# A change to a kernel

A Trainium2 kernel in raw Bass. Each change is traced through the code before it is run; then its result is given, and at the end why.

## The inputs

From the reference program:

~~~python
D_MODEL = 1024
BATCH = 1
SEQ = 512
DEPTH = 1
POOL_WINDOWS = (2, 4, 8, 16)
N_POOL_GROUPS = len(POOL_WINDOWS)
POOL_WIDTH = D_MODEL
POOL_GROUP = POOL_WIDTH // N_POOL_GROUPS
HEAD_DIM = 64
N_Q_HEADS = D_MODEL // HEAD_DIM
N_KV_HEADS = 2
GQA_GROUP = N_Q_HEADS // N_KV_HEADS
WINDOW = 128
BLOCK = 128
ROPE_DIM = HEAD_DIM // 4
ROPE_THETA = 500000.0
Q_WIDTH = N_Q_HEADS * HEAD_DIM
KV_WIDTH = N_KV_HEADS * HEAD_DIM
D_FF = 2816
CONV_WIDTH = 3
EPS = 1e-6
IN_WIDTH = POOL_WIDTH + Q_WIDTH + 2 * KV_WIDTH + 2 * D_MODEL
N_META = 16
GRID_W = 64
DN_HEADS = 4
DN_HEAD_DIM = 128
DN_WIDTH = DN_HEADS * DN_HEAD_DIM
DN_CHUNK = 64
CONV_W = 5
AT_Q_HEADS = 8
AT_KV_HEADS = 2
AT_HEAD_DIM = 64
AT_WIDTH = AT_Q_HEADS * AT_HEAD_DIM
AT_KV_WIDTH = AT_KV_HEADS * AT_HEAD_DIM
Q_BLOCK = 128
ROPE_THETA_2 = 10000.0
ROPE_AXIS_DIM = AT_HEAD_DIM // 2
D_FF_2 = 4 * D_MODEL
MIX_WIDTH = DN_WIDTH + AT_WIDTH
IN_COLS = 4 * DN_WIDTH + 4 * DN_HEADS + AT_WIDTH + 2 * AT_KV_WIDTH
def setup_inputs(seed=0):
    out = dict(first_inputs(seed))
    for name, value in second_inputs(seed + 1).items():
        if name != "x":
            out[name + "_2"] = value
    return out
def setup_inputs(seed=0):
    import zlib
    import numpy as np
    out = dict(_drawn_inputs(seed))
    spreads = {}
    factors = {'q_norm': 8.0,
     'k_norm': 8.0,
     'sinks': 53.69,
     'conv_b': 3.098,
     'dn_out_norm_2': 11.736,
     'q_norm_2': 24.29,
     'k_norm_2': 24.654,
     'norm_mix_pre_2': 2.869,
     'norm_mix_post_2': 4.116,
     'norm_mlp_pre_2': 15.132,
     'norm_mlp_post_2': 57.929}
    for name, (base, spread) in spreads.items():
        noise = np.random.default_rng([zlib.crc32(name.encode()), seed]).standard_normal(out[name].shape)
        drawn = base * np.exp(spread * noise) if base else spread * noise
        out[name] = __import__('jax').numpy.asarray(drawn.astype(out[name].dtype))
    for name, factor in factors.items():
        out[name] = (out[name] * factor).astype(out[name].dtype)
    return out
~~~

## The kernel

This version passes the check below. Parts that the changes do not touch are left out, as marked.

~~~python
from contextlib import ExitStack
import concourse.bass as bass
import numpy as np
from concourse import mybir
P = 128
F32 = mybir.dt.float32
F32R = mybir.dt.float32r
I32 = mybir.dt.int32
ALU = mybir.AluOpType
ACT = mybir.ActivationFunctionType
AX = mybir.AxisListType.X
T = 512
META = 16
L = META + T
HALF = L // 2
D = 1024
KT = D // P
# ... lines 18 to 23 left out
U_POOLIN = 0
U_KV = U_POOLIN + 8
U_Q = U_KV + 2
U_PM = U_Q + 8
U_GATE = U_PM + 2
# ... lines 29 to 43 left out
NV = 0
# ... lines 45 to 56 left out
def constants():
# ... lines 58 to 81 left out
    ang = np.zeros((P, L), np.float32)
# ... lines 83 to 86 left out
def wait(eng, sem, value):
    if isinstance(value, int) and value <= 0:
        return
    eng.wait_ge(sem, value)
# ... lines 91 to 96 left out
    def settle(self):
        self.eng.wait_ge(self.sem, self.base + self.n)
def build(nc, w_stream, w_ba, x_t, vec, cst, cst1, cst2, pos, out):
    ctx = ExitStack()
    with ctx:
# ... lines 102 to 105 left out
        ps = ctx.enter_context(nc.psum_tensor("ps", [P, 8, 512], F32))
        raw = [sb(f"raw{i}", [P, 8, P]) for i in range(2)]
        w_hi = [sb(f"w_hi{i}", [P, 8, P], F32R) for i in range(4)]
        w_lo = [sb(f"w_lo{i}", [P, 8, P], F32R) for i in range(4)]
        xT = sb("xT", [P, KT, L])
# ... lines 111 to 114 left out
        h_hi5, h_lo5 = (h[:].rearrange("p a b -> p (a b)")[:, 0:KT * T].rearrange("p (a b) -> p a b", b=T) for h in (h_hi, h_lo))
# ... lines 116 to 121 left out
        V = sb("V", [P, NV])
        ones = sb("ones", [P, P])
        AC = 23700
# ... lines 125 to 127 left out
        def vcol(name, i=0):
            return V[:, VOFF[name] + i:VOFF[name] + i + 1]
        class Area:
            def __init__(self, at=0):
                self.at = at
            def __call__(self, *shape):
                n = int(np.prod(shape))
# ... lines 135 to 139 left out
                if len(shape) == 3:
                    a = a.rearrange("p (a b c) -> p a b c", b=shape[1], c=shape[2])
                return a
# ... lines 143 to 148 stand in the diff
        mid = ar.at
        rope_c, rope_s = ar(T), ar(T)
        W0, W1 = ar(2, L), ar(2, L)
# ... lines 152 to 154 left out
        ang, nrd, ab = t1, t2, rinv
        posi = rs[:, 0, :].bitcast(I32)
        posf = rs[:, 1, :]
# ... lines 158 to 164 left out
        invf = band[:, 320:321]
# ... lines 166 to 168 left out
        n_rs = arena[:, AC - 5 * L:AC - 4 * L]
        n_ri = arena[:, AC - 6 * L:AC - 5 * L]
# ... lines 171 to 174 left out
        DQ, DK, DV = ar(4, L), ar(4, L), ar(4, L)
# ... lines 176 to 225 left out
        split_done = [sem(f"split_done{i}") for i in range(4)]
        unit_done = [sem(f"unit_done{i}") for i in range(4)]
        names = (
            "x_loaded0 x_loaded1 v_loaded c_loaded misc_loaded c2_loaded ba_loaded out_done "
# ... lines 230 to 236 stand in the diff
            "f_done x_pool t2_read k2_side k2_sqrt k2_dve kb2_done kb2_ready v2_turned v2_ready "
            "s2_ready mx2_ready e2_ready p2_ready pT2_ready pT2_copied o2_done o2_read att_hi att_ready "
            "pads_ready c_act dn_dve dn_c dn_sq dn_ss dn_sqrt dn_ready "
# ... lines 240 to 245 left out
        S = {n: sem(n) for n in names}
        ks_done, r_done, vn_done, vn_ready, s_done, st_ready, o_done, od_ready, kdt_ready = (
            [sem(f"{n}{d}") for d in range(2)] for n in
            ("ks_done", "r_done", "vn_done", "vn_ready", "s_done", "st_ready", "o_done", "od_ready", "kdt_ready"))
        def rounds(u, i=0):
            return u // 4 + i + 1
# ... lines 252 to 258 stand in the diff
            for i in range(min(first, n)):
                body(i)
            if n > first:
# ... lines 262 to 269 left out
        def q32(b):
            return slice(32 * b, 32 * b + 32)
        def half(d, second):
# ... lines 273 to 278 stand in the diff
        LEV_DVE = {"diag": 4, "N": 5, "AL": 6, "BE": 7, "Y": 15, "Y5": 16, "Y6": 20}
        def lev_pe(name, g):
            return LEV_PE[name] + g * (2 if name in ("Y5", "X5") else 1)
# ... lines 282 to 288 left out
        REAL = slice(META, L)
# ... lines 290 to 292 left out
        def _(sp):
            sp.dma_start(xT[:, 0:4, :], x_t[:, 0:4, :]).then_inc(S["x_loaded0"], 16)
            def load(i):
                for j in range(4):
                    if j >= 2:
                        sp.wait_ge(split_done[j - 2], i + 1)
                    elif not isinstance(i, int) or i > 0:
                        sp.wait_ge(split_done[j + 2], i)
                    sp.dma_start(raw[j % 2][:].rearrange("p a b -> p (a b)"),
                                 w_stream[ds(4 * i + j), :, :].rearrange("a p n -> p (a n)")
                                 ).then_inc(raw_ready[j % 2], 16)
# ... lines 304 to 310 stand in the diff
                    sp.dma_start(band[:], cst1).then_inc(S["misc_loaded"], 16)
                    sp.dma_start(posi, pos).then_inc(S["misc_loaded"], 16)
            N_FIRST = -(-U_AT2 // 4)
            rep(sp, N_FIRST, load)
            sp.wait_ge(S["h_ready"], 32)
            sp.dma_start(arena[:, p4 + 2 * L + 640:p4 + 4 * L + 640], cst2).then_inc(S["c2_loaded"], 16)
            sp.dma_start(wba32, w_ba).then_inc(S["ba_loaded"], 16)
            with sp.Fori(N_FIRST, N_UNITS // 4, 1) as i:
                load(i)
            for f in range(KT):
                if f % 2:
                    sp.wait_ge(S["x_ready"], 24 + f // 2 + 1)
                else:
                    sp.wait_ge(S["x_pool"], f // 2 + 1)
                sp.dma_start(out[:, f, :], xT[:, f, REAL]).then_inc(S["out_done"], 16)
            sp.wait_ge(S["out_done"], 16 * KT)
        @block.gpsimd
        def _(pool):
            def split(i):
                for j in range(4):
                    pool.wait_ge(raw_ready[j % 2], 16 * (2 * i + j // 2 + 1))
                    if not isinstance(i, int) or i > 0:
                        pool.wait_ge(unit_done[j], i)
                    pool.nop(nofuse=True)
                    pool.wait_ge(S["ones_ready"], 1)
                    pool.tensor_scalar(w_hi[j][:], raw[j % 2][:], 1.0, 1.0, ALU.mult, ALU.mult).then_inc(S["pool_step"], 1)
                    pool.wait_ge(S["pool_step"], 4 * i + j + 1)
                    pool.tensor_tensor(w_lo[j][:], raw[j % 2][:], w_hi[j][:], ALU.subtract).then_inc(split_done[j], 1)
# ... lines 339 to 370 left out
            for n, c, src in ((0, 0, BE), (1, 32, BE), (2, 0, AL), (3, 32, AL)):
                pool.wait_ge(S["x11_pool"], n + 1)
                m0 = 0 if n < 2 else 16
                pool.tensor_copy(X11[q32(n), :, c:c + 32], src[q32(n), m0:m0 + 16, :]).then_inc(S["x11_pool"], 1)
# ... lines 375 to 383 left out
            for st in range(NB):
                for d in range(2):
                    blk = blk_at(st, d)
                    wait(pool, s_done[d], 2 * st)
# ... lines 388 to 395 left out
            for f in range(0, KT, 2):
                pool.wait_ge(S["f2_ready"], f + 2)
                pool.tensor_tensor(xT[:, f, REAL], xT[:, f, REAL], arena[:, f * T:(f + 1) * T], ALU.add).then_inc(S["x_pool"], 1)
        @block.scalar
        def _(act):
            step = Steps(act, S["act_step"])
            def a(o, i, f, **kw):
                return nc.scalar.activation(o, i, f, **kw)
            def square(n, f, src, cols):
                wait(act, S["sq_used"], 8 * n + f - 1)
                a(n_sq[:, f % 2, 0:cols], src, ACT.Square).then_inc(S["sq_ready"], 1)
            def inverse_root(src, tmp, dst, scale, bias, done):
                step(a(tmp, src, ACT.Ln, scale=scale, bias=bias))
                step.settle()
                a(dst, tmp, ACT.Exp, scale=-0.5).then_inc(done, 1)
# ... lines 411 to 418 stand in the diff
            def first(x):
                return x[:, 0:T]
            def high(n, cols):
                dst = h_hi if cols.start == 0 else h_hi5
# ... lines 423 to 443 stand in the diff
                    act.wait_ge(S["rope_ready"], 4)
                a(sqb[:, t % 2, :], ps[:, n % 2, :], ACT.Square)
                a(qgb[:, t % 2, :], ps[:, n % 2, :], ACT.Copy, scale=gain).then_inc(S["tile_read"], 1)
            def qk_root(t):
                act.wait_ge(S["qk_side"], t + 1)
# ... lines 449 to 460 stand in the diff
                    a(vtok.rearrange("p a b -> p (a b)"), ps[:, 7, :], ACT.Copy).then_inc(S["v_ready"], 1)
                if t > 1:
                    qk_root(t - 1)
            qk_root(8)
# ... lines 465 to 473 stand in the diff
                    act.wait_ge(S["win_ready"], 4)
                if i < 8:
                    a(GA[:, i, :], ps[:, i % 2, :], ACT.Tanh, scale=0.5, bias=vcol("b_gate", 8 + i)).then_inc(S["tile_read"], 1)
                else:
                    wait(act, S["gp_done"], i - 9)
                    a(tg[:, i % 2, :], ps[:, i % 2, :], ACT.Tanh, scale=0.5, bias=vcol("b_gate", i - 8)).then_inc(S["tile_read"], 1)
# ... lines 480 to 486 stand in the diff
                b = 16 * (n % 2)
                for m in range(4):
                    a(s[:, m, :], s[:, m, :], ACT.Exp, bias=small[:, b + m:b + m + 1], accum_out=small[:, b + 8 + m:b + 9 + m])
                a(small[:, b + 12:b + 16], small[:, b + 4:b + 8], ACT.Exp).then_inc(S["exp_ready"], 1)
            def turned(n):
                act.wait_ge(S["pT_ready"], n + 1)
                wait(act, S["pv_done"], n)
                if n >= 4:
# ... lines 495 to 500 stand in the diff
                if n < 14:
                    exps(n + 2)
                    gate(n + 2)
            high(1, REAL)
            log_set()
            for f in range(KT - 1):
                act.wait_ge(S["x_ready"], f + 1)
                square(1, f, xT[:, f, REAL], T)
            product(act, U_OUT + 7)
            for f in range(KT):
                if f == 2:
                    act.wait_ge(S["x_ready"], KT)
                    square(1, KT - 1, xT[:, KT - 1, REAL], T)
                a(h_hi5[:, f, :], xT[:, f, REAL], ACT.Copy, scale=vcol("ffn_norm", f)).then_inc(S["hi_ready"], 1)
            root(1, ps[:, 7, :], first)
            def up(i):
                for h in range(2):
                    j = 2 * i + h
                    for e, dst in ((0, cg), (1, cv)):
                        q = 2 * h + e
                        act.wait_ge(S["up_scaled"], 4 * i + q + 1)
                        if isinstance(i, int):
                            wait(act, S["m1_ready"], j - 1)
                        else:
                            act.wait_ge(S["m1_ready"], 2 * i + (h - 1))
                        a(dst[:, h, :], ps[:, q, :], ACT.Identity, scale=V[:, ds(j + VOFF["conv_w"] + 2 * 2 * FT + e * FT)],
                          bias=V[:, ds(j + VOFF["conv_b"] + e * FT)]).then_inc(S["up_act"], 1)
# ... lines 528 to 530 left out
            def m_high(src, ready, tiles):
                def body(i):
                    act.wait_ge(S[ready], 4 if isinstance(i, int) and i == 0 else tiles)
                    for j in range(4):
                        k = 4 * i + j
                        if not isinstance(i, int) or i > 0:
                            act.wait_ge(unit_done[(us + j) % 4], ring_before(us, j, i))
                        a(g_hi[:, j, :], src[:, ds(k), :].rearrange("p a b -> p (a b)"), ACT.Copy).then_inc(S["ms_hi"], 1)
# ... lines 539 to 547 left out
            for j in range(2):
                act.wait_ge(unit_done[(us + j) % 4], ring_before(us, j, 5))
# ... lines 550 to 562 left out
            def k2_in(t, n, u, gain):
                product(act, u)
                wait(act, S["k2_side"], t - 1)
                if t == 1:
                    act.wait_ge(S["ba_split"], 3)
                wait(act, S["k2_dve"], t - 1)
                a(flat(sq2[t % 2]), two(n), ACT.Square)
                a(flat(val2[t % 2]), two(n), ACT.Copy, scale=gain).then_inc(S["t2_read"], 1)
# ... lines 571 to 751 left out
            def up2(i):
                for q in range(4):
                    act.wait_ge(S["relu_ready"], 4 * i + q + 1)
                    a(M2[:, ds(4 * i + q), :].rearrange("p a b -> p (a b)"), rb[:, q, :], ACT.Square).then_inc(S["m2_ready"], 1)
# ... lines 756 to 766 left out
        def _(pe):
            mm = nc.tensor.matmul
            def unit(u, i, work):
                pe.wait_ge(split_done[u % 4], rounds(u, i))
                last = work(w_hi[u % 4], w_lo[u % 4])
                last.then_inc(unit_done[u % 4], 1)
            def tile(u, i, dst, pieces=None):
                a_hi, a_lo = (h_hi, h_lo) if pieces else (h_hi5, h_lo5)
                def work(hi, lo):
                    for k in range(KT):
                        for n, (w, h) in enumerate(((hi, a_hi), (hi, a_lo), (lo, a_hi))):
                            for p, cols in enumerate(pieces or (slice(0, T),)):
                                last = mm(dst[p], w[:, k, :], h[:, k, cols], start=(k == 0 and n == 0),
                                          stop=(k == KT - 1 and n == 2))
                    return last
                unit(u, i, work)
            def tile_pair(u, n, dst, pieces=None, order=range(KT), ready=None):
                a_hi, a_lo = (h_hi, h_lo) if pieces else (h_hi5, h_lo5)
                for e in range(2):
                    pe.wait_ge(split_done[(u + e) % 4], rounds(u + e))
                for c, k in enumerate(order):
                    if ready:
                        pe.wait_ge(*ready(k))
                    else:
                        pe.wait_ge(S["h_ready"], parts_before(n) + k + 1)
                    for e in range(2):
                        hi, lo = w_hi[(u + e) % 4], w_lo[(u + e) % 4]
                        for m, (w, h) in enumerate(((hi, a_hi), (hi, a_lo), (lo, a_hi))):
                            for p, cols in enumerate(pieces or (slice(0, T),)):
                                last = mm(dst[e][p], w[:, k, :], h[:, k, cols], start=(c == 0 and m == 0),
                                          stop=(c == KT - 1 and m == 2))
                        if c == KT - 1:
                            last.then_inc(unit_done[(u + e) % 4], 1)
            def tile_group(u, n, count):
                for e in range(count):
                    pe.wait_ge(split_done[(u + e) % 4], rounds(u + e))
                for k in range(KT):
                    pe.wait_ge(S["h_ready"], parts_before(n) + k + 1)
                    for e in range(count):
                        hi, lo = w_hi[(u + e) % 4], w_lo[(u + e) % 4]
                        for m, (w, h) in enumerate(((hi, h_hi5), (hi, h_lo5), (lo, h_hi5))):
                            last = mm(ps[:, e, :], w[:, k, :], h[:, k, :], start=(k == 0 and m == 0), stop=(k == KT - 1 and m == 2))
                        if k == KT - 1:
                            last.then_inc(unit_done[(u + e) % 4], 1)
            def squares(n, f, dst, cols):
                pe.wait_ge(S["sq_ready"], 8 * n + f + 1)
                for p, c in enumerate(cols):
                    last = mm(dst[p], ones[:], n_sq[:, f % 2, c], start=(f == 0), stop=(f == KT - 1))
                last.then_inc(S["sq_used"], 1)
            def sum_all(n):
                pe.wait_ge(S["sq_used"], 8 * (n + 1))
# ... lines 818 to 843 stand in the diff
                    pe.wait_ge(S["tile_read"], 10)
# ... lines 845 to 852 stand in the diff
                pe.wait_ge(S["pg_ready"], 2 * k + 2)
                def work(hi, lo):
                    for g in range(2):
# ... lines 856 to 877 stand in the diff
                c = slice((blk - 1) * P, (blk + 1) * P) if blk else slice(0, P)
                for m in range(2):
                    o = 256 * m + (0 if blk else P)
                    for par in range(2):
                        K = KA if g == par else KB
                        r = slice(64 * par, 64 * par + 64)
                        last = mm(ps[:, 2 + par, o:256 * m + 256], Q[r, 4 * g + 2 * half + m, blk * P:(blk + 1) * P], K[r, c],
                                  start=True, stop=True)
                last.then_inc(S["s_ready"], 1)
            def turn(n):
                blk = n // 4
                pe.wait_ge(S["p_ready"], n + 1)
                wait(pe, S["pT_copied"], n)
# ... lines 891 to 895 left out
            def values(n):
                blk, g, half = n // 4, n // 2 % 2, n % 2
                pe.wait_ge(S["pT_copied"], n + 1)
                wait(pe, S["o_read"], n // 2 - 1)
                kbs = range(0 if blk else 1, 2)
                for kb in kbs:
                    for par in range(2):
                        last = mm(ps[64 * par:64 * par + 64, 6 + n // 2 % 2, 256 * half:256 * half + 256],
# ... lines 904 to 911 stand in the diff
                    scores(n + 2)
                values(n)
                if n < 14:
                    gate(n + 2)
            pe.wait_ge(S["o_read"], 8)
            pe.wait_ge(S["tile_read"], 34)
            tile_pair(U_OUT, 1, [[ps[:, 0, :]], [ps[:, 1, :]]])
# ... lines 919 to 922 left out
            def up(i):
                for q in range(4):
                    if isinstance(i, int) and q < 2:
                        if q == 0:
                            tile_pair(U_UP, 2, [[ps[:, 0, :]], [ps[:, 1, :]]])
                            sum_all(1)
                        continue
                    if isinstance(i, int):
                        wait(pe, S["up_read"], 4 * i + q - 3)
# ... lines 932 to 953 left out
            def down_last(u0, j0, n, beside=None):
                for e in range(2):
                    pe.wait_ge(split_done[(u0 + e) % 4], rounds(u0 + e))
                pe.wait_ge(S["ms_ready"], n)
                for f in range(KT):
                    for e in range(2):
                        hi, lo = w_hi[(u0 + e) % 4], w_lo[(u0 + e) % 4]
# ... lines 961 to 963 left out
                        if f == KT - 1 and e == 0:
                            last.then_inc(unit_done[u0 % 4], 1)
# ... lines 966 to 969 left out
                pe.nop(nofuse=True).then_inc(unit_done[(u0 + 1) % 4], 1)
# ... lines 971 to 978 left out
            def wide(n, u):
                wait(pe, S["t2_read"], n - 1)
# ... lines 981 to 1258 left out
            for f in range(1, KT):
                if f > 1:
                    wait(pe, S["sq_ready"], 24 + f - 1)
# ... lines 1262 to 1286 left out
        def _(dve):
            v = nc.vector
            step = Steps(dve, S["dve_step"])
            def parts(n, cols, normal, count=KT):
                w = cols.stop - cols.start
                hi, lo = (h_hi, h_lo) if cols.start == 0 else (h_hi5, h_lo5)
                def low(f):
                    dve.wait_ge(S["hi_ready"], parts_before(n) + f + 1)
                    v.tensor_tensor(lo[:, f, :], n_h[:, f % 2, 0:w], hi[:, f, :], ALU.subtract).then_inc(S["h_ready"], 1)
                for f in range(count):
                    if f >= 2:
                        dve.wait_ge(S["h_ready"], parts_before(n) + f - 1)
                    normal(f, n_h[:, f % 2, 0:w])
                    if f:
                        low(f - 1)
                low(count - 1)
            def gained(name, cols):
                w = cols.stop - cols.start
                def normal(f, dst):
                    v.scalar_tensor_tensor(out=dst, in0=xT[:, f, cols], scalar=vcol(name, f), in1=n_ri[:, 0:w],
                                           op0=ALU.mult, op1=ALU.mult).then_inc(S["hn_ready"], 1)
# ... lines 1308 to 1342 stand in the diff
                wait(dve, S["win_ready"], g)
                src, d = u2, 1
                for n in range(g + 1):
                    dst = (W0, W1)[n % 2]
                    lo = 2 * d - 1
                    step(v.tensor_tensor(dst[:, :, lo:L], src[:, :, lo:L], src[:, :, lo - d:L - d], ALU.add))
                    step.settle()
                    src, d = dst, 2 * d
                other = W1 if src is W0 else W0
                cnt = cnt16[:, 16 * g:16 * g + 16].unsqueeze(1).to_broadcast([P, 2, 16])
                step(v.tensor_tensor(other[:, :, 0:16], src[:, :, META:META + 16], cnt, ALU.mult))
                step.settle()
                step(v.tensor_tensor(u2[:, :, META:META + 16], other[:, :, 0:16], u2[:, :, META:META + 16], ALU.subtract))
                v.scalar_tensor_tensor(out=u2[:, :, META + 16:L], in0=src[:, :, META + 16:L], scalar=1.0 / d,
                                       in1=u2[:, :, META + 16:L], op0=ALU.mult, op1=ALU.subtract).then_inc(S["win_ready"], 1)
            def window_parts(g):
                dve.wait_ge(S["win_ready"], g + 1)
                if g >= 2:
                    product(dve, U_PM)
                s = slice(2 * (g % 2), 2 * (g % 2) + 2)
                x = U[:, 2 * g:2 * g + 2, REAL]
                step(v.tensor_copy(g_hi[:, s, :], x))
                step.settle()
                v.tensor_tensor(g_lo[:, s, :], x, g_hi[:, s, :], ALU.subtract).then_inc(S["pg_ready"], 1)
            def qk(t):
                out_ = KA if t == 0 else Q[:, t - 1, :]
                dve.wait_ge(S["tile_read"], (9 if t == 0 else t + 10))
                if t == 0:
                    dve.wait_ge(S["rope_ready"], 4)
                wait(dve, S["qk_dve"], t)
                step(v.stream_shuffle(t2, qgb[:, t % 2, :], ROT1))
                step(v.tensor_tensor(t1, qgb[:, t % 2, :], rope_c, ALU.mult))
                step.settle()
                step(v.tensor_tensor(t2, t2, rope_s, ALU.mult))
                step.settle()
                step(v.tensor_tensor(t1, t1, t2, ALU.add))
# ... lines 1379 to 1394 stand in the diff
                s = sm[n % 2][:, :, lo:256]
                dve.wait_ge(S["s_ready"], n + 1)
                wait(dve, S["pT_ready"], n - 1)
                m = band[:, lo:256].unsqueeze(1).to_broadcast([P, 4, 256 - lo])
                v.tensor_tensor(s, ps[:, 2:4, :].rearrange("p a (b c) -> p (a b) c", c=256)[:, :, lo:256], m, ALU.add
# ... lines 1400 to 1404 left out
                hs = V[:, s0:s0 + 8].rearrange("p (a b) -> p a b", b=4)[:, :, 2 * (n % 2):2 * (n % 2) + 2]
# ... lines 1406 to 1411 left out
                v.tensor_tensor(four(4), four(0), hs, ALU.add).then_inc(S["mx_ready"], 1)
            def normalise(n):
                b = 16 * (n % 2)
                lo = 0 if n >= 4 else P
                s = sm[n % 2][:, :, lo:256]
                dve.wait_ge(S["exp_ready"], n + 1)
                den = small[:, b + 8:b + 12]
                step(v.tensor_tensor(den, den, small[:, b + 12:b + 16], ALU.add))
# ... lines 1420 to 1422 left out
                v.tensor_tensor(s, s, den.unsqueeze(2).to_broadcast([P, 4, 256 - lo]), ALU.mult).then_inc(S["p_ready"], 1)
            def gate_pool(i):
                dve.wait_ge(S["tile_read"], 26 + i + 1)
                dve.wait_ge(S["pm_read"], 8)
                v.scalar_tensor_tensor(out=U[:, i, REAL], in0=tg[:, i % 2, :], scalar=1.0, in1=U[:, i, REAL],
                                       op0=ALU.add, op1=ALU.mult).then_inc(S["gp_done"], 1)
            def attn_out(n):
                blk, g = n // 4, n // 2 % 2
                dve.wait_ge(S["pv_done"], n + 1)
                dve.wait_ge(S["tile_read"], 18 + 4 * g + 4)
                ga = GA[:, 4 * g:4 * g + 4, blk * P:(blk + 1) * P]
                v.scalar_tensor_tensor(out=ga, in0=ga, scalar=1.0, in1=ps[:, 6 + n // 2 % 2, :].rearrange("p (a b) -> p a b", b=P),
                                       op0=ALU.add, op1=ALU.mult).then_inc(S["o_read"], 1)
            masked_max(0)
# ... lines 1437 to 1442 stand in the diff
                    normalise(n + 1)
                if n == 5:
                    attn_out(3)
                if n % 2 and n != 3:
                    attn_out(n)
                if 7 <= n < 15:
                    gate_pool(n - 7)
            def mixed(f, dst):
                if f == 0:
                    dve.wait_ge(S["gp_done"], 8)
                    dve.wait_ge(S["o_read"], 8)
                    dve.wait_ge(S["tile_read"], 34)
                v.scalar_tensor_tensor(out=dst, in0=GA[:, f, :], scalar=0.5, in1=U[:, f, REAL], op0=ALU.mult, op1=ALU.add
                                       ).then_inc(S["hn_ready"], 1)
            parts(1, REAL, mixed)
            def add_squares(n, f):
                if f == 0:
                    return
                dve.wait_ge(S["sq_ready"], 8 * n + f + 1)
                if f > 1:
# ... lines 1463 to 1472 stand in the diff
                if f:
                    add_squares(1, f - 1)
            for f in range(KT):
                low_of("ffn_norm", 2, f)
# ... lines 1477 to 1479 left out
            def up(i):
                for h in range(2):
                    j = 2 * i + h
                    for e, dst in ((0, cg), (1, cv)):
                        q = 2 * h + e
                        w = VOFF["conv_w"] + e * FT
                        if h == 0 and e == 0:
                            product(dve, U_UP, i)
                            v.tensor_tensor(ps[:, 0, :], ps[:, 0, :], n_ri[:, 0:T], ALU.mult).then_inc(S["up_scaled"], 1)
                        if q < 3:
                            product(dve, U_UP + q + 1, i)
                            v.tensor_tensor(ps[:, q + 1, :], ps[:, q + 1, :], n_ri[:, 0:T], ALU.mult).then_inc(S["up_scaled"], 1)
                        dve.wait_ge(S["up_act"], 4 * i + q + 1)
                        v.scalar_tensor_tensor(out=dst[:, h, 1:T], in0=ps[:, q, 0:T - 1], scalar=V[:, ds(j + (w + 2 * FT))],
                                               in1=dst[:, h, 1:T], op0=ALU.mult, op1=ALU.add).then_inc(S["dve_up"], 1)
                        dve.wait_ge(S["dve_up"], 4 * i + q + 1)
                        v.scalar_tensor_tensor(out=dst[:, h, 2:T], in0=ps[:, q, 0:T - 2], scalar=V[:, ds(j + w)],
                                               in1=dst[:, h, 2:T], op0=ALU.mult, op1=ALU.add).then_inc(S["up_read"], 1)
# ... lines 1498 to 1502 left out
            def m_low(src, n0, j, i):
                dve.wait_ge(S["ms_hi"], n0 + 4 * i + j + 1)
                v.tensor_tensor(g_lo[:, j, :], src[:, ds(4 * i + j), :].rearrange("p a b -> p (a b)"), g_hi[:, j, :],
                                ALU.subtract).then_inc(S["ms_ready"], 1)
# ... lines 1507 to 1517 left out
            for f in range(KT):
                dve.wait_ge(S["f_done"], f + 1)
                v.tensor_tensor(xT[:, f, REAL], xT[:, f, REAL], ps[:, f, :], ALU.add).then_inc(S["x_ready"], 1)
# ... lines 1521 to 1529 left out
            v.tensor_tensor(wba_lo[:, :, 0:16], wba32, wba_hi[:, :, 0:16], ALU.subtract).then_inc(S["ba_split"], 1)
# ... lines 1531 to 1533 left out
            for t in range(5):
                dve.wait_ge(S["t2_read"], 1 if t == 0 else t + 2)
                wait(dve, S["k2_dve"], t)
# ... lines 1537 to 1621 left out
            def conv_norm(d):
                dst = (DQ if d < 4 else DK)[:, d % 4, :]
# ... lines 1624 to 1656 left out
            for n in range(NB):
                for d in range(2):
                    sp = 3 - blk_at(n, d)
# ... lines 1660 to 1672 left out
            kk = ps[0:META, 0, 0:64].rearrange("p (a b) -> p a b", b=META)
# ... lines 1674 to 1844 left out
def kernel(**inputs):
# ... lines 1846 to 1865 left out
    vec = np.ascontiguousarray(np.concatenate([
# ... lines 1867 to 1881 left out
~~~

## The check

Each version is built for the chip and then run in the instruction-level simulator with its race detector on. The run must end, and the outputs must be finite and agree with the reference within bounds. A version can fail by a data race, a semaphore race, a deadlock, NaN or inf, wrong values, a read of memory that it has not written, or a refusal by the build. The simulator fills memory that was never written with NaN and refuses most reads of bytes that still belong to an earlier tile.

## Change 1, to the kernel above

~~~diff
--- before.py
+++ after.py
@@ -143,6 +143,7 @@
         ar = Area()
         U = ar(8, L)
         Q = ar(8, T)
+        SQ = Q
         KA, KB = ar(T), ar(T)
         vtok = ar(NB, P)
         small = ar(64)
@@ -230,7 +231,7 @@
             "pool_step act_step dve_step "
             "sq_ready sq_used sum_done rs_ready "
             "hn_ready hi_ready h_ready x_ready ones_ready "
-            "tile_read rope_ready qk_side qk_sqrt qk_dve kb_done kb_ready v_turned v_ready "
+            "in_scaled tile_read rope_ready qk_side qk_sqrt qk_dve kb_done kb_ready v_turned v_ready "
             "win_ready pg_ready pm_read gp_done "
             "s_ready s_read mx_ready exp_ready p_ready pT_ready pT_copied pv_done o_read "
             "up_scaled up_act dve_up up_read silu_ready m1_ready relu_ready m2_ready ms_hi ms_ready f2_ready "
@@ -252,7 +253,7 @@
         def parts_before(n):
             return 8 * n - (4 if n > 4 else 0)
         def normed_before(n):
-            return parts_before(n) - (8 if n > 2 else 0)
+            return parts_before(n) - (16 if n > 2 else 8)
         def product(eng, u, i=0):
             eng.wait_ge(unit_done[u % 4], rounds(u, i))
         def rep(eng, n, body, first=1):
@@ -273,6 +274,7 @@
             return slice(64, 128) if bool(d) != bool(second) else slice(0, 64)
         def pair(d, p):
             return (2 * p + 1, 2 * p) if d else (2 * p, 2 * p + 1)
+        SUMMED = (0, 1, 3, 4)
         LEVELS = [(0, 8), (1, 0)]
         LEV_PE = {"P5": 1, "Y5": 3, "X5": 4, "P6": 7, "Y6": 9}
         LEV_ACT = {"P5": 1, "Y5": 3, "X5": 5, "P6": 11, "Y6": 13}
@@ -304,7 +306,6 @@
                     if isinstance(i, int) and i == 0:
                         if j == 0:
                             sp.dma_start(xT[:, 4:8, :], x_t[:, 4:8, :]).then_inc(S["x_loaded1"], 16)
-                            sp.dma_start(V[:], vec).then_inc(S["v_loaded"], 16)
                         if j == 1:
                             sp.dma_start(C[:], cst).then_inc(S["c_loaded"], 16)
                 if isinstance(i, int) and i == 0:
@@ -411,8 +412,8 @@
             def log_set():
                 act.preload_act_table_set("natural_log_exp_and_others")
             def root(n, src, w):
-                if n in (1, 3, 4):
-                    act.wait_ge(S["sum_done"], (n + 2) // 2)
+                if n in SUMMED:
+                    act.wait_ge(S["sum_done"], SUMMED.index(n) + 1)
                 else:
                     act.wait_ge(S["sq_used"], 8 * (n + 1))
                 inverse_root(src, w(n_rs), w(n_ri), 1.0 / D, vcol("eps"), S["rs_ready"])
@@ -423,21 +424,21 @@
                 for f in range(KT):
                     act.wait_ge(S["hn_ready"], normed_before(n) + f + 1)
                     a(dst[:, f, :], n_h[:, f % 2, 0:cols.stop - cols.start], ACT.Copy).then_inc(S["hi_ready"], 1)
+            act.dma_start(V[:], vec).then_inc(S["v_loaded"], 16)
             log_set()
-            for f in range(KT):
-                act.wait_ge(S["x_loaded0" if f < 4 else "x_loaded1"], 16)
-                square(0, f, xT[:, f, REAL], T)
-            act.wait_ge(S["v_loaded"], 16)
+            for p in range(2):
+                act.wait_ge(S[f"x_loaded{p}"], 16)
+                act.wait_ge(S["v_loaded"], 16)
+                for f in range(4 * p, 4 * p + 4):
+                    a(h_hi5[:, f, :], xT[:, f, REAL], ACT.Copy, scale=vcol("attn_norm", f)).then_inc(S["hi_ready"], 1)
+                for f in range(4 * p, 4 * p + 4):
+                    a(SQ[:, f, :], xT[:, f, REAL], ACT.Square).then_inc(S["sq_ready"], 1)
             root(0, ps[:, 7, :], first)
-            high(0, REAL)
             act.wait_ge(S["rope_ready"], 2)
             a(rope_s, nrd, ACT.Sin).then_inc(S["rope_ready"], 1)
             a(rope_c, ab, ACT.Sin, scale=-1.0, bias=vcol("half_pi")).then_inc(S["rope_ready"], 1)
-            for f in range(8):
-                product(act, U_POOLIN + f)
-                a(U[:, f, REAL], ps[:, f % 2, :], ACT.Copy).then_inc(S["tile_read"], 1)
             def qk_in(t, n, u, gain):
-                product(act, u)
+                act.wait_ge(S["in_scaled"], t + 1 if t == 0 else t + 2)
                 wait(act, S["qk_side"], t - 1)
                 wait(act, S["qk_dve"], t - 1)
                 if t == 0:
@@ -449,12 +450,13 @@
                 inverse_root(ps[:, 2 + t % 2, :], rs[:, t % 2, :], rs[:, t % 2, :], 1.0 / 64, vcol("eps"), S["qk_sqrt"])
             log_set()
             qk_in(0, 8, U_KV, vcol("k_norm"))
-            product(act, U_KV + 1)
+            act.wait_ge(S["in_scaled"], 2)
             a(vT, ps[:, 1, :], ACT.Copy).then_inc(S["tile_read"], 1)
-            qk_root(0)
             for t in range(1, 9):
                 qk_in(t, 9 + t, U_Q + t - 1, vcol("q_norm"))
                 if t == 1:
+                    qk_root(0)
+                if t == 3:
                     act.wait_ge(S["kb_done"], 1)
                     a(KB, ps[:, 6, :], ACT.Copy).then_inc(S["kb_ready"], 1)
                     act.wait_ge(S["v_turned"], 1)
@@ -465,9 +467,9 @@
             def pooled_out(k):
                 product(act, U_PM + k)
                 for j in range(4):
-                    a(U[:, 4 * k + j, REAL], ps[:, 2 + j, :], ACT.Copy, scale=vcol("pool_scale", 4 * k + j)).then_inc(S["pm_read"], 1)
+                    a(U[:, 4 * k + j, REAL], ps[:, 4 + j, :], ACT.Copy, scale=vcol("pool_scale", 4 * k + j)).then_inc(S["pm_read"], 1)
             def gate(i):
-                product(act, U_GATE + i)
+                act.wait_ge(S["in_scaled"], 10 + i + 1)
                 if i == 0:
                     act.wait_ge(S["qk_dve"], 9)
                     act.wait_ge(S["v_turned"], 1)
@@ -480,7 +482,6 @@
             gate(0)
             pooled_out(0)
             gate(1)
-            pooled_out(1)
             def exps(n):
                 s = sm[n % 2] if n >= 4 else sm[n % 2][:, :, P:2 * P]
                 act.wait_ge(S["mx_ready"], n + 1)
@@ -495,6 +496,7 @@
                     a(pT[:, 0, :], ps[:, 4, :], ACT.Copy)
                 a(pT[:, 1, :], ps[:, 5, :], ACT.Copy).then_inc(S["pT_copied"], 1)
             exps(0)
+            pooled_out(1)
             exps(1)
             for n in range(16):
                 turned(n)
@@ -818,26 +820,36 @@
                 mm(ps[:, 7, :], ones[:], n_rs[:, 0:T], start=True, stop=True).then_inc(S["sum_done"], 1)
             ALL = [slice(0, T)]
             pe.wait_ge(S["ones_ready"], 1)
-            for f in range(KT):
-                squares(0, f, [ps[:, 7, :]], ALL)
-            tile_pair(U_POOLIN, 0, [[ps[:, 0, :]], [ps[:, 1, :]]])
+            def first_tile(dst):
+                hi, lo = w_hi[U_POOLIN % 4], w_lo[U_POOLIN % 4]
+                pe.wait_ge(S["pool_step"], 1)
+                for k in range(KT):
+                    pe.wait_ge(S["h_ready"], k + 1)
+                    mm(dst, hi[:, k, :], h_hi5[:, k, :], start=(k == 0), stop=False)
+                    mm(dst, hi[:, k, :], h_lo5[:, k, :], start=False, stop=False)
+                pe.wait_ge(split_done[U_POOLIN % 4], 1)
+                for k in range(KT):
+                    last = mm(dst, lo[:, k, :], h_hi5[:, k, :], start=False, stop=(k == KT - 1))
+                last.then_inc(unit_done[U_POOLIN % 4], 1)
+            first_tile(ps[:, 0, :])
+            tile(U_POOLIN + 1, 0, [ps[:, 1, :]])
+            sum_all(0)
             for f in range(2, 8):
-                wait(pe, S["tile_read"], f - 1)
-                tile(U_POOLIN + f, 0, [ps[:, f % 2, :]])
+                wait(pe, S["tile_read"], f - 3)
+                tile(U_POOLIN + f, 0, [ps[:, f % 4, :]])
             def qk_side(t):
                 pe.wait_ge(S["tile_read"], (9 if t == 0 else t + 10))
                 wait(pe, S["qk_sqrt"], t - 1)
                 mm(ps[:, 2 + t % 2, :], cst_ap("blk64"), sqb[:, t % 2, :], start=True, stop=True).then_inc(S["qk_side"], 1)
-            pe.wait_ge(S["tile_read"], 7)
+            pe.wait_ge(S["tile_read"], 5)
             tile(U_KV, 0, [ps[:, 0, :]])
-            pe.wait_ge(S["tile_read"], 8)
+            pe.wait_ge(S["tile_read"], 6)
             tile(U_KV + 1, 0, [ps[:, 1, :]])
             pe.wait_ge(S["c_loaded"], 16)
-            qk_side(0)
             for t in range(1, 9):
                 pe.wait_ge(S["tile_read"], t + 8)
                 tile(U_Q + t - 1, 0, [ps[:, (9 + t) % 2, :]])
-                if t == 1:
+                if t == 3:
                     pe.wait_ge(S["qk_dve"], 1)
                     mm(ps[:, 6, :], cst_ap("swap"), KA, start=True, stop=True).then_inc(S["kb_done"], 1)
                     pe.wait_ge(S["rs_ready"], 1)
@@ -845,8 +857,7 @@
                     for b in range(NB):
                         last = nc.tensor.transpose(ps[:, 7, b * P:(b + 1) * P], vT[:, b * P:(b + 1) * P], cst_ap("ident"))
                     last.then_inc(S["v_turned"], 1)
-                if t > 1:
-                    qk_side(t - 1)
+                qk_side(t - 1)
             qk_side(8)
             def pooled(k):
                 pe.wait_ge(S["win_ready"], 2 * k + 2)
@@ -856,22 +867,13 @@
                         for f in range(2):
                             for kk in range(2):
                                 for n, (w, h) in enumerate(((hi, g_hi), (hi, g_lo), (lo, g_hi))):
-                                    last = mm(ps[:, 2 + 2 * g + f, :], w[:, 4 * g + 2 * f + kk, :], h[:, 2 * g + kk, :],
+                                    last = mm(ps[:, 4 + 2 * g + f, :], w[:, 4 * g + 2 * f + kk, :], h[:, 2 * g + kk, :],
                                               start=(kk == 0 and n == 0), stop=(kk == 1 and n == 2))
                     return last
                 unit(U_PM + k, 0, work)
             def gate(i):
                 pe.wait_ge(S["tile_read"], 18 + i - 1)
                 tile(U_GATE + i, 0, [ps[:, i % 2, :]])
-            gate(0)
-            pe.wait_ge(S["qk_dve"], 9)
-            pooled(0)
-            gate(1)
-            pe.wait_ge(S["pm_read"], 4)
-            pooled(1)
-            pe.wait_ge(S["pm_read"], 8)
-            pe.wait_ge(S["kb_ready"], 1)
-            pe.wait_ge(S["v_ready"], 1)
             def scores(n):
                 blk, g, half = n // 4, n // 2 % 2, n % 2
                 wait(pe, S["s_read"], n)
@@ -904,8 +906,17 @@
                                   vtok[:, blk - 1 + kb, 64 * g:64 * g + 64], pT[:, kb, 256 * par:256 * par + 256],
                                   start=(kb == kbs[0]), stop=(kb == 1))
                 last.then_inc(S["pv_done"], 1)
+            gate(0)
+            pe.wait_ge(S["kb_ready"], 1)
+            pe.wait_ge(S["v_ready"], 1)
+            pooled(0)
+            gate(1)
+            pe.wait_ge(S["qk_dve"], 9)
             scores(0)
+            pe.wait_ge(S["pm_read"], 4)
+            pooled(1)
             scores(1)
+            pe.wait_ge(S["pm_read"], 8)
             for n in range(16):
                 turn(n)
                 if n < 14:
@@ -1308,35 +1319,53 @@
                 return normal
             v.memset(ones[:], 1.0).then_inc(S["ones_ready"], 1)
             v.memset(U[:, :, 0:META], 0.0)
-            dve.wait_ge(S["v_loaded"], 16)
+            def low_of(name, n, f):
+                dve.wait_ge(S["hi_ready"], parts_before(n) + f + 1)
+                v.scalar_tensor_tensor(out=h_lo5[:, f, :], in0=xT[:, f, REAL], scalar=vcol(name, f), in1=h_hi5[:, f, :],
+                                       op0=ALU.mult, op1=ALU.subtract).then_inc(S["h_ready"], 1)
+            for p in range(2):
+                for f in range(4 * p, 4 * p + 4):
+                    low_of("attn_norm", 0, f)
+                for f in range(4 * p, 4 * p + 4):
+                    if f:
+                        dve.wait_ge(S["sq_ready"], f + 1)
+                        if f > 1:
+                            dve.wait_ge(S["sq_used"], f)
+                        v.tensor_tensor(n_rs[:, 0:T], n_rs[:, 0:T] if f > 1 else SQ[:, 0, :], SQ[:, f, :], ALU.add
+                                        ).then_inc(S["sq_used"], 2 if f == 1 else 1)
             for name, n, c in (("q_norm", 1, 0.125), ("q_norm2", 1, 0.125), ("b_gate", 16, 0.5), ("pool_scale", 8, 0.5),
                                ("dn_norm", 1, 0.5)):
                 x = V[:, VOFF[name]:VOFF[name] + n]
                 step(v.tensor_scalar(x, x, c, None, ALU.mult))
             dve.wait_ge(S["rs_ready"], 1)
-            parts(0, REAL, gained("attn_norm", REAL))
-            dve.wait_ge(S["misc_loaded"], 32)
-            step(v.tensor_copy(posf, posi))
-            step.settle()
-            step(v.tensor_scalar(ang, posf, invf, None, ALU.mult))
-            step.settle()
-            big = 12582912.0
-            step(v.tensor_scalar(ab, ang, 1.0 / (2 * np.pi), None, ALU.mult))
-            step.settle()
-            step(v.tensor_scalar(ab, ab, big, None, ALU.add))
-            step.settle()
-            step(v.tensor_scalar(ab, ab, big, None, ALU.subtract))
-            step.settle()
-            src = ang
-            for c, dst in ((6.28125, nrd), (0.0019340515136718750, ang), (1.2556659146e-06, nrd)):
-                step(v.scalar_tensor_tensor(out=dst, in0=ab, scalar=-c, in1=src, op0=ALU.mult, op1=ALU.add))
-                step.settle()
-                src = dst
-            v.tensor_scalar(nrd, nrd, 3.1415925, -3.1415925, ALU.min, ALU.max).then_inc(S["rope_ready"], 1)
-            dve.wait_ge(S["rope_ready"], 1)
-            step(v.tensor_scalar(ang, nrd, -1.0, None, ALU.mult))
-            step.settle()
-            v.tensor_tensor(ab, nrd, ang, ALU.max).then_inc(S["rope_ready"], 1)
+            def pool_in(f):
+                product(dve, U_POOLIN + f)
+                v.tensor_tensor(U[:, f, REAL], ps[:, f % 4, :], n_ri[:, 0:T], ALU.mult).then_inc(S["tile_read"], 1)
+            def scaled_in(u, bank):
+                product(dve, u)
+                v.tensor_tensor(ps[:, bank, :], ps[:, bank, :], n_ri[:, 0:T], ALU.mult).then_inc(S["in_scaled"], 1)
+            def rope_angles():
+                step(v.tensor_copy(posf, posi))
+                step.settle()
+                step(v.tensor_scalar(ang, posf, invf, None, ALU.mult))
+                step.settle()
+                big = 12582912.0
+                step(v.tensor_scalar(ab, ang, 1.0 / (2 * np.pi), None, ALU.mult))
+                step.settle()
+                step(v.tensor_scalar(ab, ab, big, None, ALU.add))
+                step.settle()
+                step(v.tensor_scalar(ab, ab, big, None, ALU.subtract))
+                step.settle()
+                src = ang
+                for c, dst in ((6.28125, nrd), (0.0019340515136718750, ang), (1.2556659146e-06, nrd)):
+                    step(v.scalar_tensor_tensor(out=dst, in0=ab, scalar=-c, in1=src, op0=ALU.mult, op1=ALU.add))
+                    step.settle()
+                    src = dst
+                v.tensor_scalar(nrd, nrd, 3.1415925, -3.1415925, ALU.min, ALU.max).then_inc(S["rope_ready"], 1)
+                dve.wait_ge(S["rope_ready"], 1)
+                step(v.tensor_scalar(ang, nrd, -1.0, None, ALU.mult))
+                step.settle()
+                v.tensor_tensor(ab, nrd, ang, ALU.max).then_inc(S["rope_ready"], 1)
             def windows(g):
                 u2 = U[:, 2 * g:2 * g + 2, :]
                 dve.wait_ge(S["tile_read"], 2 * g + 2)
@@ -1379,16 +1408,30 @@
                 step.settle()
                 dve.wait_ge(S["qk_sqrt"], t + 1)
                 v.tensor_tensor(out_, t1, rs[:, t % 2, :], ALU.mult).then_inc(S["qk_dve"], 1)
+            dve.wait_ge(S["misc_loaded"], 32)
             step(v.reciprocal(cnt16, cnt16))
             step.settle()
-            for g in range(4):
+            for g in range(3):
+                pool_in(2 * g)
+                pool_in(2 * g + 1)
                 windows(g)
                 if g < 2:
                     window_parts(g)
-            for t in range(9):
-                qk(t)
+                if g == 1:
+                    rope_angles()
+            pool_in(6)
+            pool_in(7)
+            scaled_in(U_KV, 0)
+            windows(3)
+            scaled_in(U_KV + 1, 1)
+            for t in range(1, 9):
+                scaled_in(U_Q + t - 1, (9 + t) % 2)
+                qk(t - 1)
+            scaled_in(U_GATE, 0)
+            qk(8)
             window_parts(2)
             window_parts(3)
+            scaled_in(U_GATE + 1, 1)
             def masked_max(n):
                 b = 16 * (n % 2)
                 lo = 0 if n >= 4 else P
@@ -1437,6 +1480,8 @@
             masked_max(1)
             normalise(0)
             for n in range(16):
+                if 1 <= n < 15:
+                    scaled_in(U_GATE + n + 1, (n + 1) % 2)
                 if n < 14:
                     masked_max(n + 2)
                 if n < 15:
@@ -1463,10 +1508,6 @@
                     dve.wait_ge(S["sq_used"], 8 * n + f)
                 v.tensor_tensor(n_rs[:, 0:T], n_rs[:, 0:T] if f > 1 else n_sq[:, 0, 0:T], n_sq[:, f % 2, 0:T], ALU.add
                                 ).then_inc(S["sq_used"], 2 if f == 1 else 1)
-            def low_of(name, n, f):
-                dve.wait_ge(S["hi_ready"], parts_before(n) + f + 1)
-                v.scalar_tensor_tensor(out=h_lo5[:, f, :], in0=xT[:, f, REAL], scalar=vcol(name, f), in1=h_hi5[:, f, :],
-                                       op0=ALU.mult, op1=ALU.subtract).then_inc(S["h_ready"], 1)
             for f in range(KT):
                 product(dve, U_OUT + f)
                 v.tensor_tensor(xT[:, f, REAL], xT[:, f, REAL], ps[:, f % 2, :], ALU.add).then_inc(S["x_ready"], 1)
~~~

### Trace

1. The diff, hunk by hunk.
 - `SQ = Q` aliases 8 tiles of T.
 - A semaphore `in_scaled` is added.
 - `normed_before` subtracts 8 more.
 - `SUMMED` renumbers `sum_done`.
 - The V load moves from SP to the ACT queue.
 - ACT writes `h_hi5` as x times gain and squares into SQ. Its U copies go, and `qk_in`, the vT copy and `gate` wait on `in_scaled`. The KB/vtok copies move to t == 3, `pooled_out` reads banks 4-7, and `pooled_out(1)` follows `exps(0)`.
 - PE gets `first_tile` and `sum_all(0)`, uses banks `f % 4` for pool tiles, and is reordered around `pooled` and `scores`.
 - DVE makes `h_lo5`, sums squares, scales U tiles from PSUM by `n_ri`, scales projections in place, defers the rope angles, and in the attention loop calls `scaled_in(U_GATE + n + 1, ...)` for 1 <= n < 15.

2. Is V loaded before its readers? ACT waits `v_loaded` 16 before its first `attn_norm` copy. DVE's `low_of` waits `hi_ready` f+1, posted by those copies, so its V reads and the later in-place gains follow the load.

3. Squares. DVE at f=1 waits `sq_ready` 2 and adds 2 to `sq_used`; f=2 waits 2 and gives 3; f=7 waits 7 and gives 8. `sum_all(0)` waits 8, then raises `sum_done` to 1. `SUMMED.index` gives waits 1, 2, 3, 4 for n=0, 1, 3, 4, matching one extra sum. The read-after-write on `n_rs` has a `sq_used` wait, which the Trainium skill asks for between dependent VectorE instructions. This closes.

4. The `hn_ready` base: phase 0 no longer posts 8, so n=1 starts at 8-8=0 and n=3 at 24-16=8. The counts agree.

5. `first_tile`: `pool_step` 1 is posted by the write of `w_hi[0]`. The lo pass waits `split_done[0]` 1. Only the first matmul has `start` true, and bank 0 holds one group. Tile f=4 reuses bank 0 after `tile_read` 1, f=7 bank 3 after 4; KV takes bank 0 after 5 (tile 4 read) and bank 1 after 6. `qk_side(0)` takes bank 2 after 9. These are ordered.

6. Does `n_ri` survive until the last gate? It lies at 23700-3168=20532. The printed allocations reach 9920 at `mid`, then rope 10944 and W 13056. The lines allocating the other temporaries are left out, so an overlap is neither shown nor assumed.

7. The q/k sequence. `in_scaled` is 1 for KV, 2 for KV+1, 3 to 10 for Q0 to Q7. DVE at t=1 scales Q0 (3); ACT does `qk_in(1)` and then `qk_root(0)`; PE posts `qk_side(0)` after Q0; DVE then finishes `qk(0)`. At t=3 PE waits `qk_dve` 1 and posts `kb_done`, and ACT copies KB. At t=8 ACT needs `in_scaled` 10 and `qk_dve` 7, both posted. ACT's wait for rope values needs `rope_angles`, which DVE issues after `windows(1)` without needing ACT's sines. No cycle here.

8. `tile_read` is now posted by two engines: 8 by DVE, then ACT. ACT's ninth needs `in_scaled` 1, issued after `pool_in(7)`, so the order is fixed. The total before gates is 8 + 1 + 1 + 8 = 18, and gate i completes at 18+i+1; `mixed` waits 34, which agrees.

9. Pre-loop attention. PE: gate(0), pooled(0) on banks 4-7 after `kb_ready` and `v_ready`, gate(1), scores(0), pooled(1) after `pm_read` 4, scores(1). DVE scales gate 0 (11), `qk(8)`, window parts 2 and 3, gate 1 (12), `masked_max(0)`, `masked_max(1)`, `normalise(0)`. ACT's `pooled_out(0)` needs only gate(0) and PM 0. Everything proceeds, and `turn(0)` uses bank 5 after `pm_read` 8.

10. The main loop, with the DVE stream by hand. n=0: no `scaled_in`; `masked_max(2)`, `normalise(1)`. `in_scaled` stays 12. n=1: `scaled_in(U_GATE + 2, 0)` waits for PE gate(2), which needs `tile_read` 19 (ACT gate 0) and `values(0)`; both arrive. `in_scaled` becomes 13. Then `masked_max(3)`, `normalise(2)`, and since `n % 2 and n != 3`, `attn_out(1)`.

11. What does `attn_out(1)` wait for? g = 1 // 2 % 2 = 0, so `dve.wait_ge(S["tile_read"], 18 + 4 * g + 4)` is 22, which is gate(3) completed by ACT. ACT's gate(3) now begins `act.wait_ge(S["in_scaled"], 10 + i + 1)`, that is 14. The fourteenth increment is `scaled_in(U_GATE + 3, 1)`, issued by DVE at n=2, after `attn_out(1)` in its own stream.

12. Could anything else post either count? `in_scaled` is incremented only in `scaled_in`; by then there are 2 + 8 + 3 = 13 calls. ACT passes gates 0, 1, 2, so `tile_read` stops at 21. The printed posters are `pool_in`, `qk_in`, the vT copy and `gate`, and ACT issues gate(3) in order, so 22 cannot come. Before the change ACT waited only on PE's product, so no such loop existed. The cycle closes: DVE waits on ACT, ACT on a later DVE instruction.

13. The same pattern recurs at n=5, where `attn_out(3)` wants `tile_read` 26 while gates only through 6 are scaled (25). It would be reached later.

14. Weighing: the early phases order their accesses in the printed lines, and the `n_ri` placement rests on unseen lines. The cycle in steps 10-12 depends on program order alone and holds on every schedule. The forecast is a run that stops with VectorE at `tile_read` 22 and ScalarE at `in_scaled` 14.

Verdict before the run: it deadlocks (chance of passing: 3 in 100).

### Result

The version deadlocked.

~~~text
DeadlockException: Deadlock detected!
simulate(): machine quiescent with 16 timeline(s) still parked — deadlock:
  Core 0: ACT waits for DVE, DVE waits for ACT.
  The program has branches, so an instruction said to be still to come may never run.
  Core 0: ACT is stuck at I-603 (Activation, kernel.py:404): in_scaled (Sem130) is 13 and must be >= 14. DVE I-7393 (TensorTensor, kernel.py:1346) would add 1, but comes 1 instruction after I-7391, where DVE is stuck; 12 more instructions would add to it.
  Core 0: DVE is stuck at I-7391 (TensorScalarPtr, kernel.py:1477): tile_read (Sem131) is 21 and must be >= 22. ACT I-603 (Activation, kernel.py:404) would add 1, but ACT is stuck at it; 12 more instructions would add to it.
  Core 0: PE is stuck at I-2566 (Matmult, kernel.py:905): pT_copied (Sem150) is 2 and must be >= 3. ACT I-606 (Activation, kernel.py:404) would add 1, but comes 2 instructions after I-603, where ACT is stuck; 13 more instructions would add to it.
  Core 0: PL is stuck at I-
~~~

## Trying a fix

Step 11 found it: at n=1, `attn_out(1)` holds VectorE at `tile_read` 21 of 22, while ScalarE's gate(3) holds at `in_scaled` 13 of 14. Gate n + 2 must be scaled within iteration n, before `attn_out`; this also mends step 13's `attn_out(3)`.

~~~diff
--- before.py
+++ after.py
@@ -1481,10 +1481,10 @@
             normalise(0)
             for n in range(16):
-                if 1 <= n < 15:
-                    scaled_in(U_GATE + n + 1, (n + 1) % 2)
                 if n < 14:
                     masked_max(n + 2)
                 if n < 15:
                     normalise(n + 1)
+                if n < 14:
+                    scaled_in(U_GATE + n + 2, n % 2)
                 if n == 5:
                     attn_out(3)
~~~

Gate 3 is scaled before `attn_out(1)` and gate 7 before `attn_out(3)`. Each new wait needs TensorE past `values(n)`, whose `p_ready` and `o_read` counts were posted in earlier iterations; `masked_max(n + 2)` already stands ahead. Fourteen loop calls keep the total of 26 in `in_scaled`, 16 of them gates. What remains is a later fault that the deadlock hid, such as the unseen placement of `n_ri`; a pass is likely. Chance of passing: 86 in 100.

The patched version passed the check.

The run confirms that scaling gate n + 2 ahead of `attn_out` ends the cycle, for `attn_out(3)` too; it was not run on a chip. The cause's "must be scaled within iteration n" is too strong: as far as the `tile_read` waits of `attn_out` go, the counts demand only gate 3 before `attn_out(1)` and gate 7 before `attn_out(3)`. The patch cures the fault.

## Why change 1 failed

The rule comes from the code: a wait must not depend on an increment that follows it in its own stream, directly or through another engine. Before the change, the old gate 3 itself waited only for TensorE's product, and nothing ahead of it needed VectorE to be past `attn_out(1)`.

A chip would hang too: both waits are unsatisfiable, which the Trainium skill's page "Debugging Trainium Hangs" lists as a cause (not run).

The trace in hindsight. The forecast was right, and steps 10 to 12, which decided it, hold. Step 12's "ACT waited only on PE's product" holds for the waits inside the old gate(3); `exps(3)` ahead of it needs `mx_ready` 4, which `masked_max(3)` posts before `attn_out(1)`.

Step 13's second cycle is real by count, though the failing run stopped before it. The patched version does not have it: at n = 5 gate 7 is scaled before `attn_out(3)`. Step 6 rested on left-out allocations of the temporaries; the failing run stopped too early to settle that for the later gates, while the run of the patched version raised no objection in the simulator.

To carry over. When a change puts a new stage of one engine ahead of another engine's work in a software-pipelined loop, check every older wait that depends, directly or through another engine, on that work's count: where such a wait stands in the new stage's own stream, the stage it depends on must be issued before it.
